# A change to a kernel

A Trainium2 kernel in raw Bass. Each change is traced through the code before it is run; then its result is given, and at the end why.

## The inputs

From the reference program:

~~~python
D_MODEL = 1024
BATCH = 1
SEQ = 1024
DEPTH = 1
GLA_HEADS = 4
GLA_DK = 64
GLA_DV = 128
GLA_GATE_RANK = 16
GLA_GATE_TAU = 16.0
GLA_CHUNK = 64
DIFF_HEADS = 4
DIFF_DK = 64
DIFF_DV = 2 * DIFF_DK
ROPE_DIM = DIFF_DK // 4
ROPE_THETA = 500000.0
Q_BLOCK = 128
MIX_WIDTH = GLA_HEADS * GLA_DV + DIFF_HEADS * DIFF_DV
IN_SPLITS = [
    GLA_HEADS * GLA_DK,
    GLA_HEADS * GLA_DK,
    GLA_HEADS * GLA_DV,
    GLA_GATE_RANK,
    GLA_HEADS * GLA_DV,
    2 * DIFF_HEADS * DIFF_DK,
    2 * DIFF_HEADS * DIFF_DK,
    DIFF_HEADS * DIFF_DV,
]
IN_WIDTH = int(sum(IN_SPLITS))
SPLIT_IDX = [int(v) for v in np.cumsum(IN_SPLITS)[:-1]]
PEER_HEADS = 8
PEER_NKEYS = 128
PEER_EXPERTS = PEER_NKEYS * PEER_NKEYS
PEER_QDIM = 256
PEER_TOPK = 16
PEER_TOKEN_BLOCK = 128
RMS_EPS = 1e-6
kernel_name = "hymba_gla_diffattn_peer_block"
_drawn_inputs = setup_inputs
def setup_inputs(seed: int = 0) -> dict:
    key = jax.random.key(seed)
    ks = jax.random.split(key, 24)
    f32 = jnp.float32
    L, D = DEPTH, D_MODEL
    nrm = lambda k, shape, sc: jax.random.normal(k, shape, f32) * sc
    x = jax.random.normal(ks[0], (BATCH, SEQ, D), f32)
    offsets = jax.random.randint(ks[1], (BATCH, 1), 0, 4096, dtype=jnp.int32)
    positions = (jnp.arange(SEQ, dtype=jnp.int32)[None, :] + offsets).astype(jnp.int32)
    return {
        "x": x,
        "positions": positions,
        "g_mix": 1.0 + nrm(ks[2], (L, D), 0.1),
        "w_in": nrm(ks[3], (L, D, IN_WIDTH), D ** -0.5),
        "w_gla_gate": nrm(ks[4], (L, GLA_GATE_RANK, GLA_HEADS * GLA_DK), GLA_GATE_RANK ** -0.5),
        "b_gla_gate": nrm(ks[5], (L, GLA_HEADS * GLA_DK), 0.1),
        "g_gla_out": 1.0 + nrm(ks[6], (L, GLA_DV), 0.1),
        "g_q": 1.0 + nrm(ks[7], (L, DIFF_DK), 0.1),
        "g_k": 1.0 + nrm(ks[8], (L, DIFF_DK), 0.1),
        "lambda_q1": nrm(ks[9], (L, DIFF_DK), 0.1),
        "lambda_k1": nrm(ks[10], (L, DIFF_DK), 0.1),
        "lambda_q2": nrm(ks[11], (L, DIFF_DK), 0.1),
        "lambda_k2": nrm(ks[12], (L, DIFF_DK), 0.1),
        "g_diff_sub": 1.0 + nrm(ks[13], (L, DIFF_DV), 0.1),
        "w_out": nrm(ks[14], (L, MIX_WIDTH, D), MIX_WIDTH ** -0.5),
        "g_ffn": 1.0 + nrm(ks[15], (L, D), 0.1),
        "w_peer_q": nrm(ks[16], (L, D, PEER_HEADS * PEER_QDIM), D ** -0.5),
        "peer_sub_keys": nrm(ks[17], (L, PEER_HEADS, 2, PEER_NKEYS, PEER_QDIM // 2), (PEER_QDIM // 2) ** -0.5),
        "peer_u": nrm(ks[18], (L, PEER_EXPERTS, D), D ** -0.5),
        "peer_v": nrm(ks[19], (L, PEER_EXPERTS, D), 0.5),
    }
def setup_inputs(seed=0):
    import zlib
    import numpy as np
    out = dict(_drawn_inputs(seed))
    spreads = {}
    factors = {'lambda_q1': 2.794, 'lambda_k1': 5.286}
    for name, (base, spread) in spreads.items():
        noise = np.random.default_rng([zlib.crc32(name.encode()), seed]).standard_normal(out[name].shape)
        drawn = base * np.exp(spread * noise) if base else spread * noise
        out[name] = __import__('jax').numpy.asarray(drawn.astype(out[name].dtype))
    for name, factor in factors.items():
        out[name] = (out[name] * factor).astype(out[name].dtype)
    return out
~~~

## The kernel

This version passes the check below. Parts that the changes do not touch are left out, as marked.

~~~python
from contextlib import ExitStack
import numpy as np
import concourse.bass as bass
from concourse import mybir
F32 = mybir.dt.float32
F16 = mybir.dt.float16
BF16 = mybir.dt.bfloat16
I32 = mybir.dt.int32
U32 = mybir.dt.uint32
ALU = mybir.AluOpType
ACT = mybir.ActivationFunctionType
AX = mybir.AxisListType
P = 128
SEQ = 1024
D = 1024
KT = D // P
NT = SEQ // P
HALF = 512
GLA_H, GLA_DK, GLA_DV, GLA_RANK, GLA_TAU, CHUNK = 4, 64, 128, 16, 16.0, 64
DIFF_H, DIFF_DK, DIFF_DV = 4, 64, 128
ROPE = DIFF_DK // 4
HROPE = ROPE // 2
# ... lines 23 to 25 left out
PEER_H, NKEYS, QDIM, TOPK = 8, 128, 256, 16
PICKS = PEER_H * TOPK
S_ACT = 16.0
S_W = 64.0
UNSCALE = 1.0 / (S_ACT * S_W)
BASE = 64
class Names:
    pass
class Chain:
    def __init__(self, eng, sem, at=0):
        self.eng, self.sem, self.at, self.n = eng, sem, at, 0
    def step(self, ins):
        self.n += 1
        ins.then_inc(self.sem, 1)
    def wait(self):
        self.eng.wait_ge(self.sem, self.at + self.n)
    def link(self, ins):
        self.step(ins)
        self.wait()
# ... lines 45 to 52 stand in the diff
        return self.nc.alloc_semaphore(f"{self.tag}_{name}")
def lanes(ap, *shape):
    axis = shape[0]
    return ap.unsqueeze(axis).broadcast_to(list(shape[1:]))
class Constants:
    def __init__(self, nc, io, T, S):
        self.nc, self.io, self.T = nc, io, T
# ... lines 60 to 102 left out
        c.step(self.nc.gpsimd.affine_select(out=self.T.ident[:], in_=self.T.ident[:], compare_op=ALU.not_equal, fill=1.0,
                                       base=0, pattern=[[-1, P]], channel_multiplier=1))
        c.step(self.nc.gpsimd.affine_select(out=self.T.causal[:], in_=self.T.causal[:], compare_op=ALU.is_ge, fill=-1e30,
                                       base=0, pattern=[[-1, P]], channel_multiplier=1))
        c.step(self.nc.gpsimd.affine_select(out=self.T.tri[:], in_=self.T.tri[:], compare_op=ALU.is_ge, fill=0.0,
                                       base=0, pattern=[[1, P]], channel_multiplier=-1))
# ... lines 109 to 151 left out
def split_mm(pe, out, a_hi, a_lo, b_hi, b_lo, first, last):
    pe.matmul(out, a_hi, b_hi, start=first, stop=False)
    pe.matmul(out, a_hi, b_lo, start=False, stop=False)
    return pe.matmul(out, a_lo, b_hi, start=False, stop=last)
COLS = [("qk", 0, 512), ("ga", 1024, GLA_RANK), ("gv", 512, 512), ("gr", 1040, 512), ("dq", 1552, 512),
        ("dk", 2064, 512), ("dv", 2576, 512)]
GA_T = SEQ // 4
XR = 4
def project_in(nc, io, T):
    with ExitStack() as ctx:
        S = Space(nc, ctx, "a")
# ... lines 163 to 207 left out
        for name, _, _ in COLS:
# ... lines 209 to 258 left out
        def _(act):
            act.sem_inc(acc_free, BASE)
            def split_w(c, pieces=range(PIECES)):
# ... lines 262 to 264 left out
                for q in pieces:
                    r = c * PIECES + q
                    act.wait_ge(w_loaded[r % 2], 16 * (r // 2 + 1))
                    for j in range(2):
                        k = 2 * q + j
                        last = nc.scalar.activation(w_hi[:, c % 2, k, 0:n], w_in[:, r % 2, j, 0:n], ACT.Copy,
                                                    scale=T.g_mix[:, k:k + 1])
# ... lines 272 to 281 left out
            for t in range(NT):
                act.wait_ge(x_turned, t + 1)
                nc.scalar.activation(T.act_hi[:, :, t * P:(t + 1) * P], turned[t % 2][:], ACT.Copy,
                                     scale=S_ACT).then_inc(hi_done, 1)
# ... lines 286 to 290 left out
            for half in range(2):
                if half:
                    const.sines(act)
                for j in range(4):
                    r = 4 * half + j
                    act.wait_ge(acc_full, r + 1)
                    nc.scalar.activation(T.gqk[:, j, half * HALF:(half + 1) * HALF], acc[r % 4][:], ACT.Copy,
                                         scale=UNSCALE).then_inc(acc_free, 1)
            split_w(2)
            for r in range(4):
                act.wait_ge(acc_full, first_result[1] + r + 1)
                nc.scalar.activation(ga[:, r * GA_T:(r + 1) * GA_T], acc[r][0:GLA_RANK, 0:GA_T], ACT.Copy,
                                     scale=UNSCALE).then_inc(ga_out, 1)
            act.wait_ge(ga_out, 4)
            act.sem_inc(acc_free, 4)
            for c in range(2, len(COLS)):
# ... lines 307 to 319 left out
                with act.Fori(0, NT // 4) as i:
                    for b in range(4):
                        act.wait_ge(acc_full, first_result[c] + 4 * i + b + 1)
                        if name in gains:
                            n0 = 8 * (name == "dk")
                            nc.scalar.activation(sq[:, b % 2, :], acc[b][:], ACT.Square,
                                                 scale=UNSCALE * DIFF_DK ** -0.5).then_inc(head_sq, 1)
                            act.wait_ge(head_ss, n0 + 4 * i + b + 1)
                        else:
                            f = ACT.Silu if name == "gr" else ACT.Copy
                            nc.scalar.activation(dest[name][:, bass.ds(4 * i + b, 1), :].rearrange("p a n -> p (a n)"),
                                                 acc[b][:], f, scale=UNSCALE).then_inc(acc_free, 1)
        @block.vector
        def _(dve):
# ... lines 334 to 344 left out
            def scale(t):
# ... lines 346 to 348 left out
            def rope(x, c):
                v = x[:].rearrange("p t (h d) -> p t h d", d=DIFF_DK)
                x1, x2 = v[:, :, :, 0:HROPE], v[:, :, :, HROPE:ROPE]
                shape = [P, NT, 8, HROPE]
# ... lines 353 to 363 left out
            for t in range(NT):
                dve.wait_ge(hi_done, t + 1)
                toks = slice(t * P, (t + 1) * P)
                nc.vector.scalar_tensor_tensor(T.act_lo[:, :, toks], turned[t % 2][:], S_ACT, T.act_hi[:, :, toks],
                                               ALU.mult, ALU.subtract).then_inc(lo_done, 1)
# ... lines 369 to 417 left out
        def _(pe):
            def turn(t):
                pe.wait_ge(normed, t + 1)
                if t >= 2:
                    pe.wait_ge(lo_done, t - 1)
                for k in range(KT):
                    last = pe.transpose(turned[t % 2][:, k, :], x_in[:, t % XR, k * P:(k + 1) * P], T.ident[:])
                last.then_inc(x_turned, 1)
# ... lines 426 to 432 left out
            for half in range(2):
                if half:
                    pe.wait_ge(lo_done, NT)
                toks = slice(half * HALF, (half + 1) * HALF)
# ... lines 437 to 449 left out
            for r in range(4):
                pe.wait_ge(acc_free, BASE - 3 + first_result[1] + r)
                toks = slice(r * GA_T, (r + 1) * GA_T)
# ... lines 453 to 457 left out
            for c in range(2, len(COLS)):
                pe.wait_ge(w_lo_done, PIECES * (c + 1))
                with pe.Fori(0, NT // 4) as i:
                    for b in range(4):
                        pe.wait_ge(acc_free, BASE - 3 + first_result[c] + 4 * i + b)
                        toks = bass.ds(i * (4 * P) + b * P, P)
# ... lines 464 to 467 left out
                if COLS[c][0] == "gv":
                    pe.wait_ge(ga_out, 4)
                    for ct in range(2):
                        for half in range(2):
                            toks = slice(half * HALF, (half + 1) * HALF)
# ... lines 473 to 476 left out
def gla_states(nc, io, T):
    KVR = 4
    with ExitStack() as ctx:
        S = Space(nc, ctx, "b")
# ... lines 481 to 505 left out
        def _(pe):
# ... lines 507 to 513 left out
            for t in range(NT):
                pe.wait_ge(ke_out, t + 1)
                for c in range(2):
# ... lines 517 to 519 left out
                    rows = slice(c * CHUNK, (c + 1) * CHUNK)
# ... lines 521 to 570 left out
def gla_outputs(nc, io, T):
    with ExitStack() as ctx:
        S = Space(nc, ctx, "g")
# ... lines 574 to 603 left out
        def _(pe):
            def scores(t):
                if t >= 2:
                    pe.wait_ge(masked, t - 1)
                for h in range(GLA_H):
                    r = slice((h % 2) * GLA_DK, (h % 2 + 1) * GLA_DK)
                    toks = slice(t * P, (t + 1) * P)
# ... lines 611 to 613 left out
            def outputs(t):
# ... lines 615 to 617 left out
                for h in range(GLA_H):
# ... lines 619 to 621 left out
                    for c in range(2):
                        toks = slice(t * P + c * CHUNK, t * P + (c + 1) * CHUNK)
# ... lines 624 to 626 left out
            def turn(t):
                pe.wait_ge(o_out, t + 1)
                if t >= 2:
                    pe.wait_ge(lo_done, t - 1)
                for h in range(GLA_H):
                    last = pe.transpose(turned[t % 2][:, h, :], o_n[:, t % 2, h, :], T.ident[:])
                last.then_inc(o_turned, 1)
# ... lines 634 to 642 left out
        def _(act):
            for t in range(NT + 2):
# ... lines 645 to 653 left out
                if t >= 2:
                    act.wait_ge(o_turned, t - 1)
                    nc.scalar.activation(T.act_hi[:, 0:GLA_H, (t - 2) * P:(t - 1) * P], turned[t % 2][:], ACT.Copy,
                                         scale=S_ACT).then_inc(hi_done, 1)
# ... lines 658 to 691 left out
def diff_attention(nc, io, T):
    SCALE = DIFF_DK ** -0.5
    units = [(b, h) for b in range(NT) for h in range(DIFF_H)]
    with ExitStack() as ctx:
        S = Space(nc, ctx, "d")
        q_hi, q_lo, k_hi, k_lo = (S.sb(n, [P, DIFF_H, SEQ], F16) for n in ("q_hi", "q_lo", "k_hi", "k_lo"))
        ident = S.sb("ident", [P, P], BF16)
# ... lines 699 to 789 left out
            def turn(b):
                pe.wait_ge(o_out, DIFF_H * (b + 1))
                if b:
                    pe.wait_ge(lo_done, b)
                for h in range(DIFF_H):
                    last = pe.transpose(turned[:, h, :], o_n[:, b % 2, h, :], T.ident[:])
                last.then_inc(o_turned, 1)
# ... lines 797 to 858 left out
        def _(dve):
# ... lines 860 to 896 left out
            def turned_lo(b):
                dve.wait_ge(hi_done, b + 1)
                toks = slice(b * P, (b + 1) * P)
# ... lines 900 to 915 left out
def project_out(nc, io, T):
    with ExitStack() as ctx:
        S = Space(nc, ctx, "o")
# ... lines 919 to 962 left out
        def _(pe):
            def project(t):
                if t >= 2:
                    pe.wait_ge(h_done, t - 1)
                toks = slice(t * P, (t + 1) * P)
# ... lines 968 to 975 left out
            def turn(t):
                pe.wait_ge(normed, t + 1)
                if t >= 2:
                    pe.wait_ge(lo_done, t - 1)
                for k in range(KT):
                    last = pe.transpose(turned[t % 2][:, k, :], xs[:, t % 2, k * P:(k + 1) * P], T.ident[:])
                last.then_inc(x_turned, 1)
# ... lines 983 to 988 left out
        def _(act):
# ... lines 990 to 992 left out
            for t in range(NT + 1):
# ... lines 994 to 999 left out
                if t:
                    act.wait_ge(x_turned, t)
                    nc.scalar.activation(T.act_hi[:, :, (t - 1) * P:t * P], turned[(t - 1) % 2][:], ACT.Copy,
                                         scale=S_ACT).then_inc(hi_done, 1)
        @block.vector
        def _(dve):
# ... lines 1006 to 1010 left out
            for t in range(NT + 1):
# ... lines 1012 to 1021 left out
                if t:
                    dve.wait_ge(hi_done, t)
                    toks = slice((t - 1) * P, t * P)
                    nc.vector.scalar_tensor_tensor(T.act_lo[:, :, toks], turned[(t - 1) % 2][:], S_ACT,
                                                   T.act_hi[:, :, toks], ALU.mult, ALU.subtract).then_inc(lo_done, 1)
S_U = 64.0
EARLY_R = 2
EARLY_S = 3
BLOCK = 64
NBLOCK = SEQ // BLOCK
TB = 32
NTB = SEQ // TB
N_EARLY = EARLY_R * PEER_H + EARLY_S * NBLOCK
class EarlyTiles:
    def __init__(self, nc, io, T, S, ring, first, count):
        self.nc, self.T, self.ring = nc, T, ring
        rows = io.peer_u[0, first * P:(first + count) * P, :]
        self.u_rows = rows.rearrange("(c b p) d -> c b p d", b=ring, p=P)
        self.kept_rows = T.kept[first * P:(first + count) * P, :].rearrange("(c b p) t -> c b p t", b=ring, p=P)
        self.u_in = [S.sb(f"u_in{b}", [P, D]) for b in range(ring)]
        self.u_hi = [S.sb(f"u_hi{b}", [P, KT, P], F16) for b in range(ring)]
        self.u_lo = [S.sb(f"u_lo{b}", [P, KT, P], F16) for b in range(ring)]
        self.u_all = S.sb("u_all", [P, KT, P])
        self.gel = [S.sb(f"gel{b}", [P, SEQ]) for b in range(ring)]
        self.u_ps = S.ps("u_ps", [P, KT, P])
        self.hid = [S.ps(f"hid{b}", [P, HALF]) for b in range(2)]
        self.u_loaded = [S.sem(f"u_loaded{b}") for b in range(ring)]
        self.u_turned = S.sem("u_turned")
        self.u_hi_done = S.sem("u_hi_done")
        self.u_all_done = S.sem("u_all_done")
        self.u_lo_done = S.sem("u_lo_done")
        self.hid_done = S.sem("hid_done")
        self.gelu_done = S.sem("gelu_done")
        self.kept = [S.sem(f"kept{b}") for b in range(ring)]
    def prime_tensor(self, pe):
        pe.sem_inc(self.hid_done, BASE)
    def prime_scalar(self, act):
        act.sem_inc(self.u_all_done, BASE)
        act.sem_inc(self.gelu_done, BASE)
        for b in range(self.ring):
            act.sem_inc(self.kept[b], BASE)
    def prime_gpsimd(self, pool):
        pool.sem_inc(self.u_lo_done, BASE)
    def load(self, sp, c, b, again=True):
        if again:
            sp.wait_ge(self.u_turned, (c - 1) * self.ring + b + 1)
        sp.dma_start(self.u_in[b][:], self.u_rows[c, b]).then_inc(self.u_loaded[b], 16)
    def keep(self, sp, c, b):
        sp.wait_ge(self.gelu_done, BASE + 2 * (c * self.ring + b) + 2)
        sp.dma_start(self.kept_rows[c, b], self.gel[b][:]).then_inc(self.kept[b], 16)
    def all_kept(self, sp, count):
        for b in range(self.ring):
            sp.wait_ge(self.kept[b], BASE + 16 * (count // self.ring))
    def turn(self, pe, c, b):
        pe.wait_ge(self.u_loaded[b], c * 16 + 16)
        pe.wait_ge(self.u_all_done, BASE + c * self.ring + b)
        for k in range(KT):
            last = pe.transpose(self.u_ps[:, k, :], self.u_in[b][:, k * P:(k + 1) * P], self.T.ident[:])
        last.then_inc(self.u_turned, 1)
    def split(self, act, c, b):
        n = c * self.ring + b
        act.wait_ge(self.u_turned, n + 1)
        act.wait_ge(self.hid_done, BASE + 2 * (n - self.ring) + 2)
        self.nc.scalar.activation(self.u_hi[b][:], self.u_ps[:], ACT.Copy, scale=S_U).then_inc(self.u_hi_done, 1)
        act.wait_ge(self.u_lo_done, BASE + n)
        self.nc.scalar.activation(self.u_all[:], self.u_ps[:], ACT.Copy, scale=S_U).then_inc(self.u_all_done, 1)
    def low(self, pool, c, b):
        n = c * self.ring + b
        pool.wait_ge(self.u_hi_done, n + 1)
        pool.wait_ge(self.u_all_done, BASE + n + 1)
        self.nc.gpsimd.tensor_tensor(self.u_lo[b][:], self.u_all[:], self.u_hi[b][:],
                                     ALU.subtract).then_inc(self.u_lo_done, 1)
    def hidden(self, pe, c, b, half):
        n = c * self.ring + b
        if half == 0:
            pe.wait_ge(self.u_lo_done, BASE + n + 1)
        pe.wait_ge(self.gelu_done, BASE + 2 * (n - 1) + half + 1)
        toks = slice(half * HALF, (half + 1) * HALF)
# ... lines 1100 to 1102 left out
        last.then_inc(self.hid_done, 1)
    def gelu(self, act, c, b, half):
# ... lines 1105 to 1107 left out
        act.wait_ge(self.hid_done, BASE + 2 * n + half + 1)
        self.nc.scalar.activation(self.gel[b][:, half * HALF:(half + 1) * HALF], self.hid[half][:], ACT.Gelu,
                                  scale=1.0 / (S_U * S_ACT)).then_inc(self.gelu_done, 1)
NSET = 2 * PEER_H
FLOOR = -3.0e38
def retrieve(nc, io, T):
    with ExitStack() as ctx:
        S = Space(nc, ctx, "r")
        E = EarlyTiles(nc, io, T, S, EARLY_R, 0, EARLY_R * PEER_H)
# ... lines 1117 to 1167 left out
            def step(hh, b, first=False, last=False):
                h = 2 * hh + b
                if not last:
                    sp.wait_ge(w_lo_done, h + 2)
                    load_w(h + 2)
                if not (first and b == 0):
                    E.keep(sp, h - 1, 1)
                    E.load(sp, h, 1)
                E.keep(sp, h, 0)
                if not (last and b):
                    E.load(sp, h + 1, 0)
                else:
                    E.keep(sp, h, 1)
# ... lines 1181 to 1195 left out
        def _(pe):
            E.prime_tensor(pe)
            def queries(h, slot, first=False, sets=(0, 1)):
                pe.wait_ge(w_lo_done, h + 1)
                for m, half in ((m, half) for m in sets for half in range(2)):
# ... lines 1201 to 1205 left out
                    toks, cols = slice(half * HALF, (half + 1) * HALF), slice(m * P, (m + 1) * P)
# ... lines 1207 to 1221 left out
            def step(hh, b, first=False, last=False):
                h = 2 * hh + b
                before = not (first and b == 0)
                if before:
                    E.turn(pe, h - 1, 1)
                else:
                    E.turn(pe, h, 0)
                if not (last and b):
                    queries(h + 1, 1 - b)
                    scores(h + 1)
                if before:
                    E.hidden(pe, h - 1, 1, 0)
                    E.turn(pe, h, 0)
                    E.hidden(pe, h - 1, 1, 1)
                E.hidden(pe, h, 0, 0)
                if last and b:
                    E.turn(pe, h, 1)
                E.hidden(pe, h, 0, 1)
                if last and b:
                    E.hidden(pe, h, 1, 0)
                    E.hidden(pe, h, 1, 1)
# ... lines 1243 to 1268 left out
        def _(act):
            E.prime_scalar(act)
            def split_w(h, slot):
                act.wait_ge(w_loaded, 16 * h + 16)
                nc.scalar.activation(w_in[:], w_in[:], ACT.Copy, scale=S_W).then_inc(w_scaled, 1)
                act.wait_ge(w_scaled, h)
                nc.scalar.activation(w_hi[slot][:], w_in[:], ACT.Copy).then_inc(w_hi_done, 1)
            def queries_out(h, sets=(0, 1)):
                for m, half in ((m, half) for m in sets for half in range(2)):
                    r = 2 * m + half
                    act.wait_ge(q_done, 4 * h + r + 1)
                    nc.scalar.activation(q_t[:, m, half * HALF:(half + 1) * HALF],
                                         bank[r][:].rearrange("p a b -> p (a b)"), ACT.Copy,
                                         scale=UNSCALE).then_inc(q_out, 1)
            def scores_out(h, first=False, sets=(0, 1)):
                if not first:
                    act.wait_ge(s_used, h)
                for m in sets:
                    for g in range(2):
                        act.wait_ge(scored, 4 * h + 2 * m + g + 1)
                        nc.scalar.activation(s[:, 4 * g:4 * g + 4, m, :], bank[2 * m + g][:],
                                             ACT.Copy).then_inc(s_out, 1)
            def step(hh, b, first=False, last=False):
                h = 2 * hh + b
                before = not (first and b == 0)
                if before:
                    E.split(act, h - 1, 1)
                else:
                    E.split(act, h, 0)
                if not last:
                    split_w(h + 2, b)
                if not (last and b):
                    act.wait_ge(scored, 4 * h + 4)
                    queries_out(h + 1)
                    scores_out(h + 1)
                if before:
                    E.gelu(act, h - 1, 1, 0)
                    E.split(act, h, 0)
                    E.gelu(act, h - 1, 1, 1)
                if last and b:
                    E.gelu(act, h, 0, 0)
                    E.split(act, h, 1)
                    for r in range(3):
                        E.gelu(act, h, (r + 1) // 2, (r + 1) % 2)
                act.wait_ge(shifted, h + 1)
                nc.scalar.activation(weight[:], weight[:], ACT.Exp).then_inc(weighted, 1)
                if not (last and b):
                    for half in range(2):
                        E.gelu(act, h, 0, half)
            act.wait_ge(w_loaded, 16)
            nc.scalar.activation(w_hi[0][:], w_in[:], ACT.Copy, scale=S_W).then_inc(w_hi_done, 1)
            for r in range(4):
                act.wait_ge(keys_turned, r + 1)
                nc.scalar.activation(keys_t[:, 4 * r:4 * r + 4, :], bank[r][:], ACT.Copy).then_inc(keys_out, 1)
# ... lines 1323 to 1333 left out
            for r in range(6):
                act.wait_ge(all_turned, r + 1)
                n, g = r // 2, r % 2
                nc.scalar.activation(T.picked_t[n][:, g * HALF:(g + 1) * HALF], bank[r % 4][:].rearrange(
                    "p a b -> p (a b)"), ACT.Copy).then_inc(all_out, 1)
        @block.gpsimd
        def _(pool):
            E.prime_gpsimd(pool)
            def low_w(h, slot):
                pool.wait_ge(w_hi_done, h + 1)
                nc.gpsimd.tensor_tensor(w_lo[slot][:], w_in[:], w_hi[slot][:], ALU.subtract).then_inc(w_lo_done, 1)
            def step(hh, b, first=False, last=False):
                h = 2 * hh + b
                if not (first and b == 0):
                    E.low(pool, h - 1, 1)
                else:
                    E.low(pool, h, 0)
                if not last:
                    low_w(h + 2, b)
                if not (first and b == 0):
                    E.low(pool, h, 0)
                if last and b:
                    E.low(pool, h, 1)
                for n in range(2):
                    pool.wait_ge(found, 2 * h + n + 1)
                    got = match[:, n].rearrange("p (t k) a -> p t k a", t=NT)
                    nc.gpsimd.tensor_tensor(got, got, top_f[:, b, :, n, :].unsqueeze(2).broadcast_to(
                        [P, NT, TOPK, TOPK]), ALU.mult).then_inc(matched, 1)
# ... lines 1362 to 1370 left out
        def _(dve):
            dve.sem_inc(index_done, BASE)
            dve.wait_ge(w_hi_done, 1)
            nc.vector.scalar_tensor_tensor(w_lo[0][:], w_in[:], S_W, w_hi[0][:], ALU.mult,
                                           ALU.subtract).then_inc(w_lo_done, 1)
            def top16(c, groups):
                marks = [0, 0]
                steps = 0
                def settled(g):
                    dve.wait_ge(c.sem, c.at + marks[g])
# ... lines 1381 to 1405 left out
            STEPS = 140
            def step(hh, b, first=False):
# ... lines 1408 to 1424 left out
                nc.vector.tensor_tensor(weight[:], best[:], best[:, :, 0:1].broadcast_to([P, NT, TOPK]),
                                        ALU.subtract).then_inc(shifted, 1)
# ... lines 1427 to 1452 left out
BANK_T = 4
S_G = 1024.0
def spread_weights(nc, io, T):
    RING = 4
    STEPS = BLOCK // BANK_T
    with ExitStack() as ctx:
        S = Space(nc, ctx, "e")
        E = EarlyTiles(nc, io, T, S, EARLY_S, EARLY_R * PEER_H, EARLY_S * NBLOCK)
        iota = S.sb("iota", [P, P], F16)
        left = [S.sb(f"left{r}", [P, BANK_T, P], F16) for r in range(RING)]
        right = [S.sb(f"right{r}", [P, 2, BANK_T, P], F16) for r in range(RING)]
        w_hi16 = S.sb("w_hi16", [P, SEQ], F16)
        w_hi = S.sb("w_hi", [P, SEQ])
        stage = [S.sb(f"stage{b}", [P, NKEYS, TB]) for b in range(2)]
        tab = [S.ps(f"tab{r}", [P, BANK_T, P]) for r in range(RING)]
        vec_step = S.sem("vec_step")
        built = S.sem("built")
# ... lines 1470 to 1475 stand in the diff
        @block.vector
        def _(dve):
            c = Chain(dve, vec_step)
            c.link(nc.vector.tensor_scalar(w_lo, w_lo, S_G, None, ALU.mult))
            c.step(nc.vector.tensor_copy(iota[:], T.iota[:]))
            c.link(nc.vector.tensor_copy(w_hi16[:], w_lo))
            c.link(nc.vector.tensor_copy(w_hi[:], w_hi16[:]))
            c.link(nc.vector.tensor_tensor(w_lo, w_lo, w_hi[:], ALU.subtract))
            with dve.Fori(0, NBLOCK) as blk:
                for s in range(STEPS):
# ... lines 1486 to 1488 left out
                                            lanes(key2_t[:, bass.ds(blk * BLOCK + s * BANK_T, BANK_T)], 2, P, BANK_T, P),
                                            ALU.is_equal)
                    for j in range(BANK_T):
                        tok = bass.ds(blk * BLOCK + (s * BANK_T + j), 1)
                        nc.vector.tensor_scalar(right[r][:, 0, j, :], iota[:], key1_t[:, tok], w_hi[:, tok],
                                                ALU.is_equal, ALU.mult)
# ... lines 1495 to 1500 stand in the diff
            pe.sem_inc(spread, BASE)
            def step(blk, last):
                for s in range(STEPS):
                    n, r = blk * STEPS + s, s % RING
                    pe.wait_ge(built, n + 1)
                    pe.wait_ge(out, BASE - RING + 1 + n)
                    for j in range(BANK_T):
                        for part in range(2):
                            mm = pe.matmul(tab[r][:, j, :], left[r][:, j, :], right[r][:, part, j, :],
                                           start=part == 0, stop=part == 1)
                    mm.then_inc(spread, 1)
                    if s in HALVES:
                        b, half = HALVES[s]
                        if half == 0 and b + 1 < EARLY_S:
                            E.turn(pe, blk, b + 1)
                        elif half == 0 and not last:
                            E.turn(pe, blk + 1, 0)
                        E.hidden(pe, blk, b, half)
            E.turn(pe, 0, 0)
# ... lines 1520 to 1525 stand in the diff
            act.sem_inc(out, BASE)
            for b in range(2):
                act.sem_inc(stored[b], BASE)
            def step(blk, last):
                for s in range(STEPS):
                    n, r = blk * STEPS + s, s % RING
                    slot, at = s // (STEPS // 2), s % (STEPS // 2) * BANK_T
                    if at == 0:
                        act.wait_ge(stored[slot], BASE + blk * 16)
                    act.wait_ge(spread, BASE + 1 + n)
                    nc.scalar.activation(stage[slot][:, :, at:at + BANK_T],
                                         tab[r][:].rearrange("p t i -> p i t"), ACT.Copy).then_inc(out, 1)
                    if s in HALVES:
                        b, half = HALVES[s]
                        if half == 0 and b + 1 < EARLY_S:
                            E.split(act, blk, b + 1)
                        elif half == 0 and not last:
                            E.split(act, blk + 1, 0)
                        E.gelu(act, blk, b, half)
            E.split(act, 0, 0)
# ... lines 1546 to 1551 stand in the diff
            with pool.Fori(0, NBLOCK) as blk:
                for b in range(EARLY_S):
                    E.low(pool, blk, b)
        @block.sync
        def _(sp):
            def step(blk, last):
                for b in range(EARLY_S):
                    E.keep(sp, blk, b)
                    if not last:
                        E.load(sp, blk + 1, b)
                    if b >= 1:
                        sp.wait_ge(out, BASE + blk * STEPS + b * (STEPS // 2))
                        sp.dma_start(T.dense.rearrange("(c b) j r -> c b j r", b=2)[blk, b - 1],
# ... lines 1565 to 1570 stand in the diff
            for slot in range(2):
                sp.wait_ge(stored[slot], BASE + 16 * NBLOCK)
            E.all_kept(sp, EARLY_S * NBLOCK)
S_A = 64.0
GROUP = 4
NE = NKEYS
def experts(nc, io, T):
    LOOP = 2 * GROUP
    LATE = (NE - N_EARLY) // LOOP
# ... lines 1580 to 1591 stand in the diff
        v_hi = [[S.sb(f"v_hi{g}{j}", [P, D], F16) for j in range(GROUP)] for g in range(2)]
        v_lo = [[S.sb(f"v_lo{g}{j}", [P, D], F16) for j in range(GROUP)] for g in range(2)]
        u_ps = S.ps("u_ps", [P, KT, P])
        hid = [S.ps(f"hid{b}", [P, SEQ]) for b in range(2)]
        y = [S.ps(f"y{b}", [P, HALF]) for b in range(2)]
        v_loaded = [S.sem(f"v_loaded{b}") for b in range(2)]
        g_loaded = [S.sem(f"g_loaded{b}") for b in range(2)]
        u_loaded = [S.sem(f"u_loaded{b}") for b in range(2)]
        gel_loaded = [S.sem(f"gel_loaded{b}") for b in range(2)]
        u_turned = S.sem("u_turned")
        u_hi_done = S.sem("u_hi_done")
        u_lo_done = S.sem("u_lo_done")
        hid_done = S.sem("hid_done")
        gelu_done = S.sem("gelu_done")
# ... lines 1606 to 1613 left out
        block = ctx.enter_context(nc.Block())
        YB = NT * (D // HALF)
        YS = YB // GROUP
        y_place = [(k // 2, k % 2) for k in range(YB)]
        @block.sync
        def _(sp):
# ... lines 1620 to 1629 stand in the diff
                    if m % GROUP == 0:
                        g = m // GROUP
                        sp.wait_ge(a_done, BASE + n - GROUP)
                        sp.dma_start(g_in[g][:], g_v[view, g]).then_inc(g_loaded[g], 16)
# ... lines 1634 to 1656 stand in the diff
                pe.wait_ge(u_lo_done, BASE + n)
                for k in range(KT):
                    last = pe.transpose(u_ps[:, k, :], u_in[m % 2][:, k * P:(k + 1) * P], T.ident[:])
                last.then_inc(u_turned, 1)
            def hidden(n, m):
                pe.wait_ge(u_lo_done, BASE + n + 1)
                pe.wait_ge(gelu_done, BASE + n - 1)
                for half in range(2):
                    toks = slice(half * HALF, (half + 1) * HALF)
# ... lines 1666 to 1668 left out
                last.then_inc(hid_done, 1)
            def outputs(group_n, g, part):
                if part == 0:
                    pe.wait_ge(a_lo_done, BASE + GROUP * (group_n + 1))
                    pe.wait_ge(v_lo_done, BASE + GROUP * (group_n + 1))
                for k in range(part * YS, (part + 1) * YS):
                    t, half = y_place[k]
                    pe.wait_ge(y_added, BASE + YB * group_n + k - 1)
                    for j in range(GROUP):
                        toks, cols = slice(t * P, (t + 1) * P), slice(half * HALF, (half + 1) * HALF)
                        last = split_mm(pe, y[k % 2][:], a_hi[g][j][:, toks], a_lo[g][j][:, toks],
                                        v_hi[g][j][:, cols], v_lo[g][j][:, cols], j == 0, j == GROUP - 1)
                    last.then_inc(y_done, 1)
            def step(c, m, y_too=True, u_too=True, early=False):
                n = c * LOOP + m
                if u_too and not early:
                    turn(n + 1, m + 1)
                if not early:
# ... lines 1687 to 1694 stand in the diff
                    step(c, m)
            for m in range(LOOP):
                step(LATE - 1, m, u_too=m < LOOP - 1)
            with pe.Fori(LATE, TURNS) as c:
                for m in range(LOOP):
                    step(c, m, early=True)
            for part in range(GROUP):
# ... lines 1702 to 1733 stand in the diff
                step(LATE - 1, m, u_too=m < LOOP - 1)
            with act.Fori(LATE, TURNS) as c:
                for m in range(LOOP):
                    step(c, m, early=True)
        @block.gpsimd
        def _(pool):
            pool.sem_inc(v_lo_done, BASE)
            with pool.Fori(0, TURNS) as c:
                for m in range(LOOP):
                    n = c * LOOP + m
                    g, j = m // GROUP, m % GROUP
                    pool.wait_ge(v_hi_done, BASE + n + 1)
                    nc.gpsimd.tensor_tensor(v_lo[g][j][:], v_in[m % 2][:], v_hi[g][j][:],
# ... lines 1747 to 1753 stand in the diff
            def lo_u(n, m):
                dve.wait_ge(u_hi_done, BASE + n + 1)
                nc.vector.scalar_tensor_tensor(u_lo[m % 2][:], u_ps[:], S_U, u_hi[m % 2][:], ALU.mult,
                                               ALU.subtract).then_inc(u_lo_done, 1)
            def add_y(group_n, k):
                t, half = y_place[k]
                cols = slice(half * HALF, (half + 1) * HALF)
# ... lines 1761 to 1764 left out
            def step(c, m, y_too=True, u_too=True, early=False):
                n = c * LOOP + m
                g, j = m // GROUP, m % GROUP
                if u_too and not early:
                    lo_u(n + 1, m + 1)
                if j == 0:
                    dve.wait_ge(g_loaded[g], c * 16 + 16)
                if early:
                    at = n - LATE * LOOP
                    dve.wait_ge(gel_loaded[m % 2], at * 8 + (16 - 8 * (m % 2)))
                    dve.wait_ge(a_hi_done, BASE + n - 1)
                else:
                    dve.wait_ge(gelu_done, BASE + n + 1)
                dve.wait_ge(a_lo_done, BASE + n - 1)
                nc.vector.scalar_tensor_tensor(
                    a[m % 2][:].rearrange("p (b t) -> p b t", t=TB), gel[m % 2][:].rearrange("p (b t) -> p b t", t=TB),
                    S_A / S_G, g_in[g][:].rearrange("p b (i t) -> p b i t", t=TB)[:, :, j, :], ALU.mult,
                    ALU.mult).then_inc(a_done, 1)
                if y_too:
                    add_y(2 * c + g - 1, j * YS)
                dve.wait_ge(a_hi_done, BASE + n + 1)
                nc.vector.tensor_tensor(a_lo[g][j][:], a[m % 2][:], a_hi[g][j][:], ALU.subtract).then_inc(a_lo_done, 1)
# ... lines 1787 to 1795 stand in the diff
            for m in range(LOOP):
                step(LATE - 1, m, u_too=m < LOOP - 1)
            with dve.Fori(LATE, TURNS) as c:
                for m in range(LOOP):
                    step(c, m, early=True)
            for k in range(YB):
                add_y(NE // GROUP - 1, k)
def allocate_constants(S):
    T = Names()
    T.ident = S.sb("ident", [P, P])
    T.causal = S.sb("causal", [P, P])
    T.tri = S.sb("tri", [P, P])
    T.iota = S.sb("iota", [P, P])
    T.iota_i = S.sb("iota_i", [P, P], I32)
    T.mhalf = S.sb("mhalf", [P, 8])
    T.eps = S.sb("eps", [P, 8])
    T.g_mix = S.sb("g_mix", [P, KT])
    T.g_sub = S.sb("g_sub", [P, 1])
    T.b_gate = S.sb("b_gate", [P, 2])
    T.g_gla = S.sb("g_gla", [P, GLA_DV])
    T.g_q = S.sb("g_q", [P, DIFF_DK])
    T.g_k = S.sb("g_k", [P, DIFF_DK])
    T.w_gate = S.sb("w_gate", [GLA_RANK, GLA_H * GLA_DK])
    T.sin = S.sb("sin", [P, NT, HROPE])
    T.cos = S.sb("cos", [P, NT, HROPE])
    T.neg_lam = S.sb("neg_lam", [P, 1])
    T.act_hi = S.sb("act_hi", [P, KT, SEQ], F16)
    T.act_lo = S.sb("act_lo", [P, KT, SEQ], F16)
    return T
def allocate_diff(S, T):
    T.dq = S.sb("dq", [P, NT, HALF])
    T.dk = S.sb("dk", [P, NT, HALF])
    T.dv = S.sb("dv", [P, NT, HALF])
def allocate_gla(S, T):
    T.gqk = S.sb("gqk", [P, 4, SEQ])
    T.cum = S.sb("cum", [P, 2, SEQ])
    T.gv = S.sb("gv", [P, NT, HALF])
    T.gr = S.sb("gr", [P, NT, HALF])
# ... lines 1834 to 1839 stand in the diff
    with ExitStack() as whole:
        T = allocate_constants(Space(nc, whole, "p"))
        T.dense, T.kept = dense, kept
        with ExitStack() as diff:
            allocate_diff(Space(nc, diff, "p"), T)
            with ExitStack() as gla:
# ... lines 1846 to 1850 left out
                stage(nc, gla_outputs, io, T)
            stage(nc, diff_attention, io, T)
        T.h = Space(nc, whole, "p").sb("h", [P, NT, D])
        stage(nc, project_out, io, T)
        with ExitStack() as picks:
            S = Space(nc, picks, "p")
# ... lines 1857 to 1862 stand in the diff
        "lambda_k1", "lambda_q2", "lambda_k2", "g_diff_sub", "w_out", "g_ffn", "w_peer_q", "peer_sub_keys", "peer_u",
        "peer_v"]
def kernel(**inputs):
    import numpy as _np
    import concourse.bacc as _bacc
    from concourse import mybir as _mybir
    from concourse.bass_utils import run_bass_kernel_spmd as _run
    nc = _bacc.Bacc("TRN2", target_bir_lowering=False, num_devices=1)
    arrays, io = {}, Names()
    for name in _INS:
        a = _np.ascontiguousarray(inputs[name])
        arrays[f"in_{name}"] = a
        io.__dict__[name] = nc.dram_tensor(f"in_{name}", a.shape, _mybir.dt.from_np(a.dtype),
                                           kind="ExternalInput").ap()
    io.out = nc.dram_tensor("out", (1, SEQ, D), F32, kind="ExternalOutput").ap()
# ... lines 1878 to 1880 left out
~~~

## The check

Each version is built for the chip and then run in the instruction-level simulator with its race detector on. The run must end, and the outputs must be finite and agree with the reference within bounds. A version can fail by a data race, a semaphore race, a deadlock, NaN or inf, wrong values, a read of memory that it has not written, or a refusal by the build. The simulator fills memory that was never written with NaN and refuses most reads of bytes that still belong to an earlier tile. The race detector takes semaphore waits and drains, with what follows from them, as order. Queue order serves between TensorE's matmuls and transposes, except in the row-tile case below; on another engine it does not order a compute instruction's write after an earlier compute instruction's read, whatever the distance. It also counts as data races, when nothing orders them, two engines on one PSUM bank and 32-partition quadrant, reads included; two matmuls from different row tiles of one tiling mode into one bank and quadrant; and two Pool instructions in which different Q7 cores both read or both write the same 16 partitions, the cores being counted from each operand's start partition. A wait on an engine's compute instruction covers its earlier compute instructions. Most reads of SBUF or PSUM bytes last written under another tensor's name are refused, padding included.

## Change 1, to the kernel above

~~~diff
--- before.py
+++ after.py
@@ -45,8 +45,8 @@
 class Space:
     def __init__(self, nc, ctx, tag):
         self.nc, self.ctx, self.tag = nc, ctx, tag
-    def sb(self, name, shape, dt=F32):
-        return self.ctx.enter_context(self.nc.sbuf_tensor(f"{self.tag}_{name}", shape, dt))
+    def sb(self, name, shape, dt=F32, side=None):
+        return self.ctx.enter_context(self.nc.sbuf_tensor(f"{self.tag}_{name}", shape, dt, side=side))
     def ps(self, name, shape, dt=F32):
         return self.ctx.enter_context(self.nc.psum_tensor(f"{self.tag}_{name}", shape, dt))
     def sem(self, name):
@@ -1470,6 +1470,12 @@
         spread = S.sem("spread")
         out = S.sem("out")
         stored = [S.sem(f"stored{b}") for b in range(2)]
+        F = T.first
+        next_loaded = S.sem("next_loaded")
+        next_turned = S.sem("next_turned")
+        next_hi = S.sem("next_hi")
+        next_lo = S.sem("next_lo")
+        next_hidden = S.sem("next_hidden")
         block = ctx.enter_context(nc.Block())
         key1_t, key2_t, w_lo = T.picked_t
         HALVES = {(r * STEPS + 1) // (2 * EARLY_S): (r // 2, r % 2) for r in range(2 * EARLY_S)}
@@ -1495,6 +1501,10 @@
                         last = nc.vector.tensor_scalar(right[r][:, 1, j, :], iota[:], key1_t[:, tok], w_lo[:, tok],
                                                        ALU.is_equal, ALU.mult)
                     last.then_inc(built, 1)
+            for b in range(2):
+                dve.wait_ge(next_hi, b + 1)
+                nc.vector.scalar_tensor_tensor(F.u_lo[b][:], E.u_ps[:], S_U, F.u_hi[b][:], ALU.mult,
+                                               ALU.subtract).then_inc(next_lo, 1)
         @block.tensor
         def _(pe):
             E.prime_tensor(pe)
@@ -1520,6 +1530,21 @@
             with pe.Fori(0, NBLOCK - 1) as blk:
                 step(blk, False)
             step(NBLOCK - 1, True)
+            def turn(b):
+                for k in range(KT):
+                    last = pe.transpose(E.u_ps[:, k, :], F.u_in[b][:, k * P:(k + 1) * P], T.ident[:])
+                last.then_inc(next_turned, 1)
+            pe.wait_ge(next_loaded, 32)
+            turn(0)
+            pe.wait_ge(next_lo, 1)
+            turn(1)
+            pe.wait_ge(E.gelu_done, BASE + 2 * EARLY_S * NBLOCK)
+            for half in range(2):
+                toks = slice(half * HALF, (half + 1) * HALF)
+                for k in range(KT):
+                    last = split_mm(pe, E.hid[half][:], F.u_hi[0][:, k, :], F.u_lo[0][:, k, :], T.act_hi[:, k, toks],
+                                    T.act_lo[:, k, toks], k == 0, k == KT - 1)
+                last.then_inc(next_hidden, 1)
         @block.scalar
         def _(act):
             E.prime_scalar(act)
@@ -1546,6 +1571,13 @@
             with act.Fori(0, NBLOCK - 1) as blk:
                 step(blk, False)
             step(NBLOCK - 1, True)
+            for b in range(2):
+                act.wait_ge(next_turned, b + 1)
+                nc.scalar.activation(F.u_hi[b][:], E.u_ps[:], ACT.Copy, scale=S_U).then_inc(next_hi, 1)
+            for half in range(2):
+                act.wait_ge(next_hidden, half + 1)
+                nc.scalar.activation(F.gel[0][:, half * HALF:(half + 1) * HALF], E.hid[half][:], ACT.Gelu,
+                                     scale=1.0 / (S_U * S_ACT))
         @block.gpsimd
         def _(pool):
             E.prime_gpsimd(pool)
@@ -1565,6 +1597,9 @@
                                      stage[b - 1][:].rearrange("p i t -> p (i t)")).then_inc(stored[b - 1], 16)
             for b in range(EARLY_S):
                 E.load(sp, 0, b, again=False)
+            for b in range(2):
+                rows = slice((N_EARLY + b) * P, (N_EARLY + b + 1) * P)
+                sp.dma_start(F.u_in[b][:], io.peer_u[0, rows, :]).then_inc(next_loaded, 16)
             with sp.Fori(0, NBLOCK - 1) as blk:
                 step(blk, False)
             step(NBLOCK - 1, True)
@@ -1580,12 +1615,9 @@
     TURNS = NE // LOOP
     with ExitStack() as ctx:
         S = Space(nc, ctx, "f")
-        u_in = [S.sb(f"u_in{b}", [P, D]) for b in range(2)]
         v_in = [S.sb(f"v_in{b}", [P, D]) for b in range(2)]
         g_in = [S.sb(f"g_in{b}", [P, NTB, GROUP * TB]) for b in range(2)]
-        u_hi = [S.sb(f"u_hi{b}", [P, KT, P], F16) for b in range(2)]
-        u_lo = [S.sb(f"u_lo{b}", [P, KT, P], F16) for b in range(2)]
-        gel = [S.sb(f"gel{b}", [P, SEQ]) for b in range(2)]
+        u_in, u_hi, u_lo, gel = T.first.u_in, T.first.u_hi, T.first.u_lo, T.first.gel
         a = [S.sb(f"a{b}", [P, SEQ]) for b in range(2)]
         a_hi = [[S.sb(f"a_hi{g}{j}", [P, SEQ], F16) for j in range(GROUP)] for g in range(2)]
         a_lo = [[S.sb(f"a_lo{g}{j}", [P, SEQ], F16) for j in range(GROUP)] for g in range(2)]
@@ -1620,10 +1652,10 @@
             u_v = io.peer_u[0, N_EARLY * P:NE * P, :].rearrange("(c m p) d -> c m p d", m=LOOP, p=P)
             kept_v = T.kept.rearrange("(c m p) t -> c m p t", m=LOOP, p=P)
             out_v = io.out[0].rearrange("(t p) d -> p t d", p=P)
-            def step(c, view, early):
-                first, count = (0, N_EARLY) if early else (N_EARLY, NE - N_EARLY)
-                v_v = io.peer_v[0, first * P:(first + count) * P, :].rearrange("(c m p) d -> c m p d", m=LOOP, p=P)
-                g_v = T.dense[:, :, first * TB:(first + count) * TB].rearrange("b j (c g r) -> c g j b r", g=2,
+            def step(c, view, early=False, first=False):
+                at, count = (0, N_EARLY) if early else (N_EARLY, NE - N_EARLY)
+                v_v = io.peer_v[0, at * P:(at + count) * P, :].rearrange("(c m p) d -> c m p d", m=LOOP, p=P)
+                g_v = T.dense[:, :, at * TB:(at + count) * TB].rearrange("b j (c g r) -> c g j b r", g=2,
                                                                               r=GROUP * TB)
                 for m in range(LOOP):
                     n = c * LOOP + m
@@ -1634,23 +1666,26 @@
                     if early:
                         sp.wait_ge(a_done, BASE + n - 1)
                         sp.dma_start(gel[m % 2][:], kept_v[view, m]).then_inc(gel_loaded[m % 2], 16)
-                    else:
+                    elif not (first and m < 2):
                         sp.wait_ge(u_turned, BASE + n - 1)
                         sp.dma_start(u_in[m % 2][:], u_v[view, m]).then_inc(u_loaded[m % 2], 16)
                     sp.wait_ge(v_lo_done, BASE + n - 1)
                     sp.dma_start(v_in[m % 2][:], v_v[view, m]).then_inc(v_loaded[m % 2], 16)
-            with sp.Fori(0, LATE) as c:
-                step(c, c, False)
+            for b in range(2):
+                sp.sem_inc(u_loaded[b], 16)
+            step(0, 0, first=True)
+            with sp.Fori(1, LATE) as c:
+                step(c, c)
             with sp.Fori(0, TURNS - LATE) as e:
-                step(e + LATE, e, True)
+                step(e + LATE, e, early=True)
             for t in range(NT):
                 sp.wait_ge(y_added, BASE + YB * (NE // GROUP - 1) + 2 * t + 2)
                 sp.dma_start(out_v[:, t, :], T.h[:, t, :]).then_inc(stored, 16)
             sp.wait_ge(stored, 16 * NT)
         @block.tensor
         def _(pe):
-            pe.sem_inc(u_turned, BASE)
-            pe.sem_inc(hid_done, BASE)
+            pe.sem_inc(u_turned, BASE + 2)
+            pe.sem_inc(hid_done, BASE + 1)
             pe.sem_inc(y_done, BASE)
             def turn(n, m):
                 pe.wait_ge(u_loaded[m % 2], n * 8 + (16 - 8 * (m % 2)))
@@ -1687,8 +1722,7 @@
                     hidden(n, m)
                 if y_too:
                     outputs(2 * c + m // GROUP - 1, (m // GROUP + 1) % 2, m % GROUP)
-            turn(0, 0)
-            for m in range(LOOP):
+            for m in range(1, LOOP):
                 step(0, m, y_too=m >= GROUP)
             with pe.Fori(1, LATE - 1) as c:
                 for m in range(LOOP):
@@ -1702,32 +1736,33 @@
                 outputs(NE // GROUP - 1, 1, part)
         @block.scalar
         def _(act):
-            act.sem_inc(gelu_done, BASE)
-            act.sem_inc(u_hi_done, BASE)
+            act.sem_inc(gelu_done, BASE + 1)
+            act.sem_inc(u_hi_done, BASE + 2)
             act.sem_inc(v_hi_done, BASE)
             act.sem_inc(a_hi_done, BASE)
             def hi_u(n, m):
                 act.wait_ge(u_turned, BASE + n + 1)
                 act.wait_ge(hid_done, BASE + n - 1)
                 nc.scalar.activation(u_hi[m % 2][:], u_ps[:], ACT.Copy, scale=S_U).then_inc(u_hi_done, 1)
-            def step(c, m, u_too=True, early=False):
+            def step(c, m, u_too=True, early=False, first=False):
                 n = c * LOOP + m
                 g, j = m // GROUP, m % GROUP
-                if u_too and not early:
+                if u_too and not early and not first:
                     hi_u(n + 1, m + 1)
                 if j == 0:
                     act.wait_ge(y_done, BASE + YB * (2 * c + g - 1))
                 act.wait_ge(v_loaded[m % 2], n * 8 + (16 - 8 * (m % 2)))
                 nc.scalar.activation(v_hi[g][j][:], v_in[m % 2][:], ACT.Copy).then_inc(v_hi_done, 1)
-                if not early:
+                if not early and not first:
                     act.wait_ge(hid_done, BASE + n + 1)
                     act.wait_ge(a_done, BASE + n - 1)
                     nc.scalar.activation(gel[m % 2][:], hid[m % 2][:], ACT.Gelu,
                                          scale=1.0 / (S_U * S_ACT)).then_inc(gelu_done, 1)
                 act.wait_ge(a_done, BASE + n + 1)
                 nc.scalar.activation(a_hi[g][j][:], a[m % 2][:], ACT.Copy).then_inc(a_hi_done, 1)
-            hi_u(0, 0)
-            with act.Fori(0, LATE - 1) as c:
+            for m in range(LOOP):
+                step(0, m, first=m == 0)
+            with act.Fori(1, LATE - 1) as c:
                 for m in range(LOOP):
                     step(c, m)
             for m in range(LOOP):
@@ -1747,7 +1782,7 @@
                                             ALU.subtract).then_inc(v_lo_done, 1)
         @block.vector
         def _(dve):
-            dve.sem_inc(u_lo_done, BASE)
+            dve.sem_inc(u_lo_done, BASE + 2)
             dve.sem_inc(a_done, BASE)
             dve.sem_inc(a_lo_done, BASE)
             dve.sem_inc(y_added, BASE)
@@ -1787,9 +1822,8 @@
                 if y_too:
                     for k in range(j * YS + 1, (j + 1) * YS):
                         add_y(2 * c + g - 1, k)
-            lo_u(0, 0)
             for m in range(LOOP):
-                step(0, m, y_too=m >= GROUP)
+                step(0, m, y_too=m >= GROUP, u_too=m > 0)
             with dve.Fori(1, LATE - 1) as c:
                 for m in range(LOOP):
                     step(c, m)
@@ -1834,6 +1868,13 @@
 def stage(nc, program, io, T):
     with nc.cleanup_on_exit():
         program(nc, io, T)
+def allocate_first(S):
+    F = Names()
+    F.u_in = [S.sb(f"u_in{b}", [P, D], side="right") for b in range(2)]
+    F.u_hi = [S.sb(f"u_hi{b}", [P, KT, P], F16, side="right") for b in range(2)]
+    F.u_lo = [S.sb(f"u_lo{b}", [P, KT, P], F16, side="right") for b in range(2)]
+    F.gel = [S.sb(f"gel{b}", [P, SEQ], side="right") for b in range(2)]
+    return F
 def hybrid_block(nc, io):
     dense = nc.dram_tensor("dense_weights", [NTB, NKEYS, NKEYS * TB], F32, kind="Internal").ap()
     kept = nc.dram_tensor("early_tiles", [N_EARLY * NKEYS, SEQ], F32, kind="Internal").ap()
@@ -1857,6 +1898,7 @@
             T.picked_all = S.sb("picked_all", [P, 3 * SEQ])
             T.picked_t = [T.picked_all[:, n * SEQ:(n + 1) * SEQ] for n in range(3)]
             stage(nc, retrieve, io, T)
+            T.first = allocate_first(Space(nc, whole, "x"))
             stage(nc, spread_weights, io, T)
         stage(nc, experts, io, T)
 _INS = ["x", "positions", "g_mix", "w_in", "w_gla_gate", "b_gla_gate", "g_gla_out", "g_q", "g_k", "lambda_q1",
~~~

### Trace

1. Hunks in order.
 - `Space.sb` gains `side`, passed on to `sbuf_tensor`.
 - `spread_weights` gains `F = T.first` and five semaphores: `next_loaded`, `next_turned`, `next_hi`, `next_lo`, `next_hidden`.
 - Its DVE tail fills `F.u_lo[0..1]` from `E.u_ps`. Its PE tail turns two tiles into `E.u_ps` and does the hidden product of tile 0 into `E.hid`. Its ACT tail fills `F.u_hi[0..1]` and `F.gel[0]`. SP loads `F.u_in[0..1]`.
 - `experts` takes `u_in, u_hi, u_lo, gel` from `T.first`. SP skips the first two U loads and primes `u_loaded`. PE drops `turn(0,0)` and step (0,0). ACT drops `hi_u(0,0)` and gives step (0,0) `first`. DVE drops `lo_u(0,0)` and the `lo_u` of step (0,0). Primes rise.
 - `allocate_first` is new, and is called between `retrieve` and `spread_weights`.

2. Space. Constants: 5 x 512 + 2672 = 5232 bytes; `act_hi`/`act_lo` 32768; `T.h` 32768. That makes 70768.
 Spread adds `picked_all` 12288, E 40960 (12288 + 6144 + 6144 + 4096 + 12288) and its own 51456 (256 + 4096 + 8192 + 2048 + 4096 + 32768). F adds 24576. Total 200048.
 Experts: 70768 + 24576 + 114688 (v_in 8192, g_in 32768, a 8192, a_hi and a_lo 32768, v_hi and v_lo 32768) = 210032, the same sum as before the change. The Trainium skill's SBUF page gives about 208 KiB usable, 212992 bytes, so both fit.
 F is entered on `whole` while `picks` is open and outlives it; `side="right"` keeps it off the stack that `picks` unwinds. How the builder treats `side` is not printed.

3. PE tail, `turn(0)` on `E.u_ps`. Could ACT still be reading the last early tile, n = 47? HALVES is {0:(0,0), 2:(0,1), 5:(1,0), 8:(1,1), 10:(2,0), 13:(2,1)}, so the last step runs `E.hidden(pe, 15, 2, 0)`, which waits `u_lo_done >= BASE+48`. Pool raises that after waiting `u_hi_done >= 48` and `u_all_done >= BASE+48`, which are both ACT reads of `u_ps`. With `last=True` no further `E.turn` follows. The write is ordered.
 `pe.wait_ge(next_loaded, 32)`: two DMAs share the semaphore, but 32 is the full sum, so both have landed. The DMA page's warning concerns partial counts and does not apply.

4. Chain through `u_ps`: turn(0) gives `next_turned` 1; ACT writes `F.u_hi[0]`, `next_hi` 1; DVE reads `u_ps` and writes `F.u_lo[0]`, `next_lo` 1; PE waits that before turn(1). ACT and DVE reads are separated by `next_hi`, so no bank is shared at one time. Round two is the same; DVE may still read `u_ps` while PE writes `E.hid`, which are other banks (u_ps 2, hid 2, tab 4).
 The DVE operation has one PSUM input, one SBUF input and an F16 SBUF output, which is legal.

5. Hidden product. `pe.wait_ge(E.gelu_done, BASE + 96)`: 48 tiles x 2 gelus = 96, so both `hid` banks have been read. Is `F.u_lo[0]` complete? `next_lo` 1 was waited before turn(1), and it implies `F.u_hi[0]`. ACT reads `hid[0]` after `next_hidden` 1 while PE writes `hid[1]`, another bank.
 ACT reaches its last early gelu at s = 13, before its tail waits, so PE's wait for 96 cannot circle back. No cycle exists here.

6. The last gelu has no increment, and `next_lo` 2 is waited by no one. Does anything order `F.gel[0]` and `F.u_lo[1]` against `experts`? The stage ends with `nc.Block()` and `cleanup_on_exit`. Across another boundary the code rests on the same thing: DVE's first operation in `spread_weights` reads `T.picked_t`, which ACT wrote in `retrieve`, with no wait between. The exit body is not printed, but the printed dependence needs it to order ACT before DVE, and it likely orders all engines. The tail writes sit inside the block.

7. Values. SP loads rows (64+b)*128 onward, with N_EARLY = 16+48 = 64; these are `u_v[0,0]` and `u_v[0,1]`. Scales are `S_U` and 1/(S_U*S_ACT), as in `experts`. Two half-width chains replace hidden(0), with `start` on k == 0 in each bank separately. Same numbers.

8. `experts`, SP. `u_loaded[b]` is primed with 16. The turn waits are n*8+16-8*(m%2): n=2 gives 32, n=3 gives 32, n=4 gives 48. So 32 needs the prime and one DMA. Could another increment meet it? The load of n=4 waits `u_turned >= BASE+3`, after turn(2) and therefore after that wait. Unambiguous. The skill's DMA page says a DMA semaphore must be 0 at first use. Here it holds 16 from an earlier instruction of the same queue, and `stored` holds BASE in spread, there from ACT; the threshold remains a multiple of 16 and needs the full count.
 m=2 waits `u_turned >= BASE+1`, m=3 BASE+2; the prime BASE+2 meets both. `u_in[0..1]` were read by the turns in the preceding stage, so overwriting them is safe.

9. PE begins at m=1: turn(2,2) waits `u_loaded[0] >= 32` and `u_lo_done >= BASE+2` (primed). hidden(1,1) waits `u_lo_done >= BASE+2` and `gelu_done >= BASE`, then raises `hid_done` to BASE+2. m=2: turn(3,3) waits BASE+3, supplied by `lo_u(2)`; hidden(2) needs `gelu_done >= BASE+1`, primed. y parts start at m=4, as before. From c=1 on counts agree: n=8 hidden gives `hid_done` BASE+9.

10. ACT step(0,0): v_hi, then `a_done >= BASE+1`. DVE step(0,0): `g_loaded[0] >= 16`, `gelu_done >= BASE+1` (primed), reads `gel[0]` from the earlier stage, and raises `a_done`. No cycle.
 ACT step(0,1): hi_u(2) waits `u_turned >= BASE+3` and `hid_done >= BASE+1` (primed; hidden 0 used `u_hi[0]` in spread). It writes `u_hi[0]`, giving `u_hi_done` BASE+3, which DVE's `lo_u(2,2)` waits for. The gelu of n=1 waits `hid_done >= BASE+2`. The loops run 0, then Fori 1..6, then 7 with `u_too` off at m=7: every U tile 2..63 is turned, split and lowered once.
 SP could stall before the m=2 load only on `v_lo_done >= BASE`, which is primed. Middle trip c=3, m=4, n=28: turn 29 waits `u_loaded[1] >= 29*8+8 = 240`, which is 16 + 14 DMAs (tiles 3..29). Agrees.

11. Early phase: `gel_loaded` counts from 0 and `a_done` waits are unchanged. The rename `first` to `at` leaves the views of `peer_v` and `dense` as they were. The new `F` and `turn` hide nothing used later.

12. No fault emerged. The riskiest new access is the first transpose into `E.u_ps` after the last early tile; it is closed by `pe.wait_ge(self.u_lo_done, BASE + n + 1)` in `E.hidden` at n = 47. What remains uncertain is the builder's handling of `side` and the stage exit. The forecast is that the version passes.

Verdict before the run: it passes the check (chance of passing: 86 in 100).

### Result

The version passed the check.

## Why change 1 passed

A near version deadlocked:

~~~text
DeadlockException: Deadlock detected!
simulate(): machine quiescent with 7 timeline(s) still parked — deadlock:
  Core 0: PE waits for SP, SP waits for PL, PL waits for ACT, ACT waits for PE.
  The program has branches, so an instruction said to be still to come may never run.
  Core 0: PE is stuck at I-13461 (EventSemaphore, just before kernel.py:1694): f_u_loaded0 (Sem104) is 64 and must be >= 80. SP I-12754 (DMACopy, kernel.py:1671) would add 16, but comes 4 instructions after I-18133, where SP is stuck; 2 more instructions would add to it.
[cut]
~~~

From that version to this one:

~~~diff
--- before.py
+++ after.py
@@ -1654,7 +1654,7 @@
             out_v = io.out[0].rearrange("(t p) d -> p t d", p=P)
             def step(c, view, early=False, first=False):
-                first, count = (0, N_EARLY) if early else (N_EARLY, NE - N_EARLY)
-                v_v = io.peer_v[0, first * P:(first + count) * P, :].rearrange("(c m p) d -> c m p d", m=LOOP, p=P)
-                g_v = T.dense[:, :, first * TB:(first + count) * TB].rearrange("b j (c g r) -> c g j b r", g=2,
+                at, count = (0, N_EARLY) if early else (N_EARLY, NE - N_EARLY)
+                v_v = io.peer_v[0, at * P:(at + count) * P, :].rearrange("(c m p) d -> c m p d", m=LOOP, p=P)
+                g_v = T.dense[:, :, at * TB:(at + count) * TB].rearrange("b j (c g r) -> c g j b r", g=2,
                                                                               r=GROUP * TB)
                 for m in range(LOOP):
~~~

The easiest place to break is the parameter `first` of SP's `step`. Python's name rule in the code decides: assigning to a parameter replaces its value. This version writes `at, count = (0, N_EARLY) if early else (N_EARLY, NE - N_EARLY)`, so `first` stays true only in `step(0, 0, first=True)`, and `elif not (first and m < 2):` drops just the two loads made in `spread_weights`.

The near version assigned `first, count`. In late trips `first` became `N_EARLY`, 16 + 48 = 64, which is true, so every late trip lost its loads at m = 0 and 1. The message fits. `u_loaded[0]` is primed with 16, and trip 0 adds 16 at m = 2, 4, 6: 64. PE's `turn` of tile 8 needs 8*8 + 16 = 80.

ACT then likely stops in `hi_u` for tile 8, so `v_hi_done` stays at BASE + 7, Pool cannot lower tile 7, and SP, at n = 9, waits for `v_lo_done` BASE + 8. That closes the printed circle PE, SP, PL, ACT. With `at`, trip 1 loads tile 8 first: 80 arrives.

The trace in hindsight. The forecast was right. Step 8's count of `u_loaded`, with step 10's "16 + 14 DMAs" = 240, decided it. Step 8's thresholds all lie in trip 0 and are met in the near version too; the 240, in trip 3, is reached only because `first` keeps its value. Step 11 passed the rename with "leaves the views of `peer_v` and `dense` as they were": true, but the rename also keeps the skip to one trip, which no step tested.

Step 10 is false in "only on `v_lo_done >= BASE`": before the m = 2 load SP also meets `a_done` BASE - 4, `u_turned` BASE + 1 and `v_lo_done` BASE - 1, all primed.

Steps 2 and 6 rested on the unseen `side` handling and stage exit. The pass settles both for the checker; nothing was run on a chip.

To carry over. When a change adds a flag parameter that skips work on the first trip, check that no line in the body assigns that name before the test, then count the semaphore through the second trip.
